# A change to a kernel

A Trainium2 kernel in Tile. Each change is traced through the code before it is run; then its result is given, and at the end why.

## The inputs

From the reference program:

~~~python
D_MODEL = 1024
BATCH = 1
SEQ = 256
DEPTH = 2
GRID_W = 64
CTX_LEN = 256
N_MIXERS = 3
N_MOD = 9
NORM_EPS = 1e-6
D_FF = 2816
FFT_GROUPS = 8
FFT_GROUP_W = D_MODEL // FFT_GROUPS
RET_HEADS = D_MODEL // 256
RET_DK = D_MODEL // RET_HEADS
RET_DV = 2 * RET_DK
RET_HK = RET_HEADS * RET_DK
RET_HV = RET_HEADS * RET_DV
RET_CHUNK = 128
ROPE_BASE = 10000.0
ROPE_FREQS = RET_DK // 4
S5_GROUP = 16
S5_GROUPS = D_MODEL // S5_GROUP
S5_STATE = 64
S5_DT_MIN = 0.001
S5_DT_MAX = 0.1
S5_C_STD = 0.5
N_FNET = (DEPTH + 2) // N_MIXERS
N_RET = (DEPTH + 1) // N_MIXERS
N_S5 = DEPTH // N_MIXERS
HEAD_DIM = 64
Q_BLOCK = 128
RWKV_HEADS = 8
RWKV_WIDTH = RWKV_HEADS * HEAD_DIM
RWKV_DECAY_RANK = 64
RWKV_ICLR_RANK = 64
RWKV_GATE_RANK = 128
RWKV_GN_EPS = 64e-5
NSA_Q_HEADS = 8
NSA_KV_GROUPS = 2
NSA_CMP_LEN = 32
NSA_CMP_STRIDE = 16
NSA_CMP_HIDDEN = 256
NSA_SEL_BLOCK = 64
NSA_SEL_TOPN = 16
NSA_WINDOW = 512
NSA_FORCE_SCORE = 1e9
SWA_Q_HEADS = 8
SWA_KV_HEADS = 2
SWA_WINDOW = 128
def setup_inputs(seed=0):
    out = dict(first_inputs(seed))
    for name, value in second_inputs(seed + 1).items():
        if name != "x":
            out[name + "_2"] = value
    return out
def setup_inputs(seed=0):
    import zlib
    import numpy as np
    out = dict(_drawn_inputs(seed))
    spreads = {}
    factors = {'norm_g': 2.728,
     'ln2_w_2': 3.001,
     'lnf_w_2': 2.851,
     'rwkv_k_k_2': 5.284,
     'rwkv_ln_w_2': 4.086,
     'rwkv_ln_b_2': 3.875,
     'nsa_pe_k_2': 6.996,
     'swa_sinks_2': 5.882}
    for name, (base, spread) in spreads.items():
        noise = np.random.default_rng([zlib.crc32(name.encode()), seed]).standard_normal(out[name].shape)
        drawn = base * np.exp(spread * noise) if base else spread * noise
        out[name] = jnp.asarray(drawn.astype(out[name].dtype))
    for name, factor in factors.items():
        out[name] = (out[name] * factor).astype(out[name].dtype)
    return out
~~~

## The kernel

This version passes the check below. Parts that the changes do not touch are left out, as marked.

~~~python
import math
from contextlib import ExitStack
import concourse.bass as bass
import concourse.tile as tile
from concourse import mybir
F32 = mybir.dt.float32
F32R = mybir.dt.float32r
I32 = mybir.dt.int32
U32 = mybir.dt.uint32
AF = mybir.ActivationFunctionType
ALU = mybir.AluOpType
AX = mybir.AxisListType
PSUM = bass.MemoryType.PSUM
DRAM = bass.MemoryType.DRAM
D = 1024
KC = 8
N = 256
EPS = 1e-6
def wtiles(w, cols):
    import numpy as np
    k, m = w.shape
    t = w.reshape(k // 128, 128, m // cols, cols).transpose(2, 1, 0, 3)
    return np.ascontiguousarray(t.reshape(m // cols, 128, k // 128 * cols))
def fmaj(v):
    import numpy as np
    t = np.asarray(v)
    t = t.reshape(t.shape[:-1] + (t.shape[-1] // 128, 128))
    return np.ascontiguousarray(np.moveaxis(t, -1, 0))
# ... lines 29 to 63 left out
    same = q[:, None] // 32 == q[None, :] // 32
# ... lines 65 to 81 left out
def layouts(a):
# ... lines 83 to 109 left out
    o["vecs"] = np.pad(v, ((0, 0), (0, 0), (0, 66 - v.shape[2])))
    o["low"] = np.concatenate([np.concatenate([a["rwkv_w2_2"], a["rwkv_a2_2"]], 1), a["rwkv_g2_2"]], 2)
    pe = np.stack([a["nsa_pe_k_2"], a["nsa_pe_v_2"]], 1)
    o["pe"] = pe.reshape(2, 2, 16, 128).transpose(0, 3, 1, 2)
# ... lines 114 to 121 left out
    o["wq"] = np.stack([wtiles(a["peer_wq_2"][i], 128) for i in range(2)])
    o["subk"] = a["peer_subkeys_2"].transpose(0, 4, 1, 2, 3).reshape(2, 128, 16, 128)
    o["ln2"] = a["ln2_w_2"].reshape(2, 8, 128).transpose(0, 2, 1)
    o["lnf"] = fmaj(a["lnf_w_2"])
    o["rel_bias"] = a["rel_bias_2"]
    for i in range(2):
# ... lines 128 to 130 left out
class Kern:
    def __init__(self, tc, I, out, tap=None, parts=3):
        self.parts = parts
        self.tc, self.nc, self.I, self.out = tc, tc.nc, I, out
        self._tap = tap
        self.n = 0
    def tap(self, name, ap):
        if self._tap is not None:
            self._tap(self, name, ap)
    def nm(self, s):
        self.n += 1
        return f"{s}_{self.n}"
    def t(self, pool, shape, tag, dt=F32, bufs=None):
        if bufs is None:
            return pool.tile(shape, dt, tag=tag, name=self.nm(tag))
        return pool.tile(shape, dt, tag=tag, name=self.nm(tag), bufs=bufs)
    def ps(self, tag="mm", shape=(128, 512)):
        bufs = self.banks[tag]
        return self.psum.tile(list(shape), F32, tag=tag, name=self.nm("ps" + tag), bufs=bufs)
    def load(self, pool, shape, tag, src, bufs=None, eng=None):
        x = self.t(pool, shape, tag, bufs=bufs)
        (eng or self.nc.sync).dma_start(out=x, in_=src)
        return x
    def split(self, src, hi, lo):
        self.nc.scalar.copy(out=hi, in_=src)
        self.nc.vector.tensor_tensor(out=lo, in0=src, in1=hi.bitcast(F32), op=ALU.subtract)
    def wsplit(self, src, cols, k=KC):
        raw = self.t(self.wp, [128, 2048], "wraw")
        self.nc.sync.dma_start(out=raw[:, : k * cols], in_=src)
        hi = self.t(self.wp, [128, 2048], "whi", F32R, bufs=2)
        lo = self.t(self.wp, [128, 2048], "wlo", F32R, bufs=2)
        self.split(raw[:, : k * cols], hi[:, : k * cols], lo[:, : k * cols])
        v = lambda x: x[:, : k * cols].rearrange("p (k c) -> p k c", k=k)
        return v(hi), v(lo)
    def mm3(self, out, wh, wl, xh, xl, first, last):
        mm = self.nc.tensor.matmul
        mm(out, lhsT=wh, rhs=xh, start=first, stop=False)
        mm(out, lhsT=wl, rhs=xh, start=False, stop=False)
        mm(out, lhsT=wh, rhs=xl, start=False, stop=last)
    def rinv(self, pool, h, nt, ones, nch, eps):
        nc = self.nc
        ps = self.ps("st")
        for c in range(nch):
            sq = self.t(pool, [128, 512], "sq", bufs=2)
            nc.scalar.activation(sq[:, :nt], h(c), AF.Square)
            nc.tensor.matmul(ps[:, :nt], lhsT=ones, rhs=sq[:, :nt], start=(c == 0), stop=(c == nch - 1))
        return self.rsqrt2(pool, ps[:, :nt], nt, eps)
    def rsqrt2(self, pool, v, nt, eps):
        nc = self.nc
        z = self.t(pool, [128, 512], "rz", bufs=1)
        w = self.t(pool, [128, 512], "rw", bufs=1)
        r = self.t(pool, [128, 512], "rr", bufs=1)
        nc.scalar.activation(z[:, :nt], v, AF.Abs_reciprocal_sqrt, bias=self.cst(eps))
        nc.vector.tensor_tensor(out=w[:, :nt], in0=z[:, :nt], in1=z[:, :nt], op=ALU.mult)
        nc.vector.scalar_tensor_tensor(out=w[:, :nt], in0=v, scalar=eps, in1=w[:, :nt], op0=ALU.add, op1=ALU.mult)
        nc.vector.scalar_tensor_tensor(out=r[:, :nt], in0=w[:, :nt], scalar=-3.0, in1=z[:, :nt], op0=ALU.add, op1=ALU.mult)
        return r[:, :nt]
    def cst(self, v):
        if v not in self.csts:
            x = self.cp.tile([128, 1], F32, tag=f"cst{len(self.csts)}", name=self.nm("cst"))
            self.nc.vector.memset(x, v)
            self.csts[v] = x
        return self.csts[v]
    def mods(self, l, i):
# ... lines 195 to 197 left out
        for s in need:
            ms.append(self.b1.tile([128, 8], F32, tag=f"m{l}_{i}_{s}", name=self.nm("m")))
        self.m[l, i] = ms
        def chunk(c):
            w = self.load(self.mp, [128, D], "wmod", self.I["w_modT"][l, i, c], bufs=3)
            for s in need:
                junk = self.t(self.mp, [128, D], "junk", bufs=1)
                nc.vector.scalar_tensor_tensor(out=junk, in0=w, scalar=1.0, in1=self.sc[s], op0=ALU.mult, op1=ALU.mult,
                                               accum_out=ms[s][:, c : c + 1])
            if c == 7:
                for s in need:
                    nc.vector.tensor_tensor(out=ms[s], in0=ms[s], in1=self.bmod[:, l, i, :], op=ALU.add)
                self.mod_done(l, i, need)
        return [lambda c=c: chunk(c) for c in range(8)]
    def mod_done(self, l, i, need):
        nc = self.nc
        for s in need:
            m = self.m[l, i][s]
            if i in (1, 4, 7):
                nc.vector.tensor_scalar(m, m, 1.0, -0.5, op0=ALU.add, op1=ALU.mult)
                nc.vector.tensor_tensor(out=m, in0=m, in1=self.ng[:, l, i // 3, :], op=ALU.mult)
            elif i in (2, 8):
                nc.vector.tensor_scalar(m, m, 0.5, None, op0=ALU.mult)
    def pump(self, n):
        for _ in range(n):
            if self.todo:
                self.todo.pop(0)()
# ... lines 225 to 238 left out
    def ffn(self, l, f, ns):
# ... lines 240 to 245 left out
        with tc.tile_pool(name=self.nm("ffn"), bufs=1) as fp:
            gh = self.t(fp, [128, 11, 512], "gh", F32R)
            gl = self.t(fp, [128, 11, 512], "gl", F32R)
            for half in range(2):
                for j in range(11):
                    wh, wl = self.wsplit(self.I["ffn_in"][2 * l + f, half * 11 + j], 256)
                    pa, pb = self.ps(), self.ps()
                    for c in range(KC):
                        for p, o in ((pa, 0), (pb, 128)):
                            self.mm3(p[:, :nt], wh[:, c, o : o + 128], wl[:, c, o : o + 128], xh[:, c, :nt], xl[:, c, :nt],
                                     c == 0, c == KC - 1)
                    sa = self.t(fp, [128, 512], "sa", bufs=2)
                    nc.scalar.activation(sa[:, :nt], pa[:, :nt], AF.Silu)
                    nc.vector.tensor_tensor(out=sa[:, :nt], in0=sa[:, :nt], in1=pb[:, :nt], op=ALU.mult)
                    self.split(sa[:, :nt], gh[:, j, :nt], gl[:, j, :nt])
# ... lines 261 to 268 left out
    def resid(self, p, gate, dc, ns):
        for s in range(ns):
            hs = self.h[:, dc, s * N : s * N + N]
            self.nc.vector.scalar_tensor_tensor(out=hs, in0=p[:, s * N : s * N + N], scalar=gate[s][:, dc : dc + 1], in1=hs,
                                                op0=ALU.mult, op1=ALU.add)
    def fourier(self, l):
        nc, tc = self.nc, self.tc
        xh, xl = self.xh, self.xl
        with tc.tile_pool(name="four", bufs=1) as fp:
            cw = self.load(fp, [128, 256], "cw", self.I["dft_w"])
            cn = self.load(fp, [128, 4, N], "cn", self.I["dft_n"].rearrange("p (a n) -> p a n", a=4))
            def group(k, u):
                pq = self.t(fp, [128, 4, 256], "pq", bufs=2)
                for half in range(2):
                    p = self.ps()
                    for j in range(2):
                        tt = 2 * half + j
                        nc.tensor.matmul(p[:, j * 256 : j * 256 + 256], lhsT=u[:, tt * 128 : tt * 128 + 128], rhs=cw,
                                         start=True, stop=True)
                    nc.scalar.copy(out=pq[:, 2 * half : 2 * half + 2, :], in_=p.rearrange("p (a n) -> p a n", a=2))
                f = self.ps()
# ... lines 290 to 329 left out
    def retention(self, l):
# ... lines 331 to 333 left out
        with tc.tile_pool(name="ret", bufs=1) as rp:
            lg = self.log_gamma(rp)
            rope = self.load(rp, [128, 4, N], "rope", self.I["rope"].rearrange("p (a n) -> p a n", a=4))
            dist = self.load(rp, [128, 4, 2, N], "dist", self.I["dist"].rearrange("p (a b n) -> p a b n", a=4, b=2))
            self.modnorm(l, 3, 2, lambda c, xn: self.split(xn, xh[:, c, :], xl[:, c, :]))
            def rotate(p, dst, par, scale):
                cs, sn = rope[:, 2 * par, :], rope[:, 2 * par + 1, :]
                a = self.t(rp, [128, N], "ra", bufs=2)
                b = self.t(rp, [128, N], "rb", bufs=2)
                stt(out=a, in0=p, scalar=scale, in1=cs, op0=ALU.mult, op1=ALU.mult)
                stt(out=b[0:64], in0=p[64:128], scalar=scale, in1=sn[64:128], op0=ALU.mult, op1=ALU.mult)
                stt(out=b[64:128], in0=p[0:64], scalar=scale, in1=sn[0:64], op0=ALU.mult, op1=ALU.mult)
                nc.gpsimd.tensor_tensor(out=dst, in0=a, in1=b, op=ALU.add)
            def project(hd):
                qT = self.t(rp, [128, 2, N], "qT", bufs=2)
                kT = self.t(rp, [128, 2, 512], "kT", bufs=2)
                V = self.t(rp, [128, 4, 512], "V", bufs=2)
                G = self.t(rp, [128, 4, N], "G", bufs=2)
# ... lines 352 to 384 left out
            def attend(hd, qT, kT, V, G):
                lf, lb = lg[:, hd : hd + 1], lg[:, 4 + hd : 5 + hd]
                M = self.t(rp, [128, 4, N], "M", bufs=2)
# ... lines 388 to 404 left out
                O = self.t(rp, [128, 4, N], "O", bufs=1)
# ... lines 406 to 425 left out
            def output(hd, oh, ol):
                for t in range(2):
                    wh, wl = self.wsplit(self.I["ret_out"][hd, t], 512, 4)
                    for o in range(4):
                        p = self.ps()
                        for c in range(4):
                            self.mm3(p[:, :N], wh[:, c, o * 128 : o * 128 + 128], wl[:, c, o * 128 : o * 128 + 128],
                                     oh[:, c, :], ol[:, c, :], c == 0, c == 3)
                        self.resid(p, self.m[l, 5], 4 * t + o, 1)
# ... lines 435 to 441 left out
    def block1(self):
        nc, tc, I = self.nc, self.tc, self.I
        self.k["ones_dv"] = self.load(self.b1, [128, 128], "ones_dv", I["ones_dv"])
        h = self.h = self.t(self.b1, [128, KC, 512], "h")
        nc.sync.dma_start(out=h[:, :, 0:N], in_=I["xT"])
        with tc.tile_pool(name="wp", bufs=3) as self.wp:
            mp = ExitStack()
            self.mp = mp.enter_context(tc.tile_pool(name="mp", bufs=1))
# ... lines 450 to 455 left out
            nc.sync.dma_start(out=h[:, :, N:], in_=I["ctxT"])
            self.bmod = self.load(self.b1, [128, 2, 9, 8], "bmod", I["b_mod"])
            self.ng = self.load(self.b1, [128, 2, 3, 8], "ng", I["norm_g"])
            self.xh = self.t(self.b1, [128, 8, 512], "xh", F32R)
            self.xl = self.t(self.b1, [128, 8, 512], "xl", F32R)
# ... lines 461 to 478 left out
            r = self.rinv(self.b1, lambda c: h[:, c, :N], N, self.k["ones_d"], KC, EPS)
            fg = self.load(self.b1, [128, 8], "fg", I["final_g"])
            nc.vector.tensor_scalar(fg, fg, -0.5, None, op0=ALU.mult)
        self.x = self.xs.enter_context(tc.tile_pool(name="xp", bufs=1, side="right")).tile([128, KC, N], F32, name="x_res")
# ... lines 483 to 486 left out
    def w2(self, src, cols, tag="w2"):
        x = self.t(self.p2, [128, 1024], tag, bufs=self.NW2 if tag == "w2" else 2)
        self.nc.sync.dma_start(out=x[:, :cols], in_=src)
        return x[:, :cols]
    def proj(self, src, a, n, rhs, tag="mm", wtag="w2"):
        out = []
        for g in range(0, n, 4):
            m = min(4, n - g)
            p = self.ps(tag)
            for q in range(m):
                w = self.w2(src[a + g + q], 1024, wtag).rearrange("p (k m) -> p k m", k=8)
                for c in range(KC):
                    self.nc.tensor.matmul(p[:, q * 128 : q * 128 + 128], lhsT=w[:, c], rhs=rhs[:, c, :], start=(c == 0), stop=(c == KC - 1))
            out.append((a + g, m, p.rearrange("p (c t) -> p c t", c=4)[:, :m, :]))
        return out
    def small(self, shape, tag, bufs=2):
        return self.t(self.p2, shape, tag, bufs=bufs)
    def rsq(self, v, eps, dst, z):
        nc = self.nc
        nc.scalar.activation(z, v, AF.Abs_reciprocal_sqrt, bias=self.cst(eps))
        nc.vector.tensor_tensor(out=dst, in0=z, in1=z, op=ALU.mult)
        nc.vector.scalar_tensor_tensor(out=dst, in0=v, scalar=eps, in1=dst, op0=ALU.add, op1=ALU.mult)
        nc.vector.scalar_tensor_tensor(out=dst, in0=dst, scalar=-3.0, in1=z, op0=ALU.add, op1=ALU.mult)
    def norm2(self, j, w, dst, tag="t4", ps="mm"):
        nc = self.nc
        X = self.x[:, :, j * 128 : j * 128 + 128]
        sq = self.t(self.p2, [128, 8, 128], tag, bufs=self.NT4 if tag == "t4" else 2)
        nc.scalar.activation(sq, X, AF.Square)
        ps = self.ps(ps)[:, :128]
        for c in range(KC):
            nc.tensor.matmul(ps, lhsT=self.k["ones_d"], rhs=sq[:, c, :], start=(c == 0), stop=(c == KC - 1))
        r = self.small([128, 128], "nr" + tag, 1)
        self.rsq(ps, EPS, r, self.small([128, 128], "nz" + tag, 1))
        for c in range(KC):
            nc.vector.scalar_tensor_tensor(out=dst[:, c, :], in0=X[:, c, :], scalar=w[:, c : c + 1], in1=r,
                                           op0=ALU.mult, op1=ALU.mult)
    def t4(self):
        x = self.t(self.p2, [128, 8, 128], "t4", bufs=self.NT4)
        return x[:, :4], x[:, 4:]
    def phase_a(self, l, j):
        nc, I = self.nc, self.I
# ... lines 528 to 530 left out
        mm = nc.tensor.matmul
        act = nc.scalar.activation
        if j == 0:
            self.layer_consts(l)
        L = self.lc
        uT = self.small([128, 8, 128], "uT", 1)
        self.norm2(j, L["ln1"], uT)
        self.tap(f"u{l}{j}", uT)
        RW = self.small([128, 14, 129], "RW", 1)
# ... lines 540 to 561 left out
        NQ = self.small([128, 4, 128], "NQ", 1)
# ... lines 563 to 569 left out
        SQ = self.small([128, 4, 128], "SQ", 1)
        nc.scalar.mul(SQ, p, 0.125)
        p = self.ps("mm")
# ... lines 573 to 576 left out
        V = self.small([128, 384], "V", 2)
        nc.vector.tensor_copy(V, p[:, :384])
        self.V = self.V + [V] if j else [V]
        GT = self.small([128, 8, 3], "GT", 1)
        act(GT, p[:, 384:408].rearrange("p (h b) -> p h b", h=8), AF.Sigmoid)
        OA = self.rwkv(l, j, RW)
        self.tap(f"oa{l}{j}", OA)
        OB, OC = NQ, SQ
# ... lines 585 to 587 left out
        MG = self.small([128, 8, 128], "MG", 1)
        GA = self.small([128, 8, 128], "GA", 1)
        for a, m, p in self.proj(I["w_f"][l], 27, 8, uT):
            act(GA[:, a - 27 : a - 23], p, AF.Sigmoid)
        for b, o in ((2, OC), (1, OB), (0, OA)):
            for q in range(2):
                if b:
                    sg = self.small([128, 4, 128], "sg", 1)
                    ((_, _, p),) = self.proj(I["w_f"][l], 27 + 8 * b + 4 * q, 4, uT)
                    act(sg, p, AF.Sigmoid)
                else:
                    sg = GA[:, 4 * q : 4 * q + 4]
                p = self.ps("mm")
                for d in range(4):
# ... lines 602 to 605 left out
                p = p.rearrange("p (d t) -> p d t", d=4)
                mg = MG[:, 4 * q : 4 * q + 4]
                if b == 2:
                    tt(out=mg, in0=sg, in1=p, op=ALU.mult)
                else:
                    tt(out=sg, in0=sg, in1=p, op=ALU.mult)
                    tt(out=mg, in0=mg, in1=sg, op=ALU.add)
        for a, m, p in self.proj(I["w_out"][l], 0, 8, MG):
            X = self.x[:, a : a + m, js]
            tt(out=X, in0=X, in1=p, op=ALU.add)
        self.tap(f"xa{l}{j}", self.x[:, :, js])
    def layer_consts(self, l):
        nc, I = self.nc, self.I
        v = self.load(self.p2, [128, 66], "lc", I["vecs"][l], bufs=2)
        off, d = 0, {}
        for name, n in (("ln1", 8), ("mu", 14), ("w0", 4), ("a0", 4), ("k_k", 4), ("k_a", 4), ("r_k", 4), ("ln_w", 4), ("ln_b", 4)):
            d[name] = v[:, off : off + n]
            off += n
        nc.vector.tensor_scalar(d["ln1"], d["ln1"], -0.5, None, op0=ALU.mult)
        nc.vector.tensor_scalar(d["ln_w"], d["ln_w"], -0.5, None, op0=ALU.mult)
        d["pe"] = self.load(self.p2, [128, 2, 16], "pe", I["pe"][l], bufs=1)
        d["cw2"] = self.load(self.p2, [128, 2, 2, 64], "cw2", I["cw2"][l], bufs=1)
        sk = self.small([128, 8], "sink", 1)
        nc.sync.dma_start(out=sk, in_=I["sinks"][l : l + 1, :].broadcast_to([128, 8]))
        d["sink"] = sk
        self.lc = d
    def rwkv(self, l, j, RW):
        nc, I, L = self.nc, self.I, self.lc
        tt, stt, ts = nc.vector.tensor_tensor, nc.vector.scalar_tensor_tensor, nc.vector.tensor_scalar
        mm = nc.tensor.matmul
        act = nc.scalar.activation
        B4 = [128, 4, 128]
        bc = lambda v: v[:, :, None].to_broadcast(B4)
        k = self.k
        d0, d1 = self.t4()
        d2, d3 = self.t4()
        for (a, m), d in zip(((12, 2), (4, 4), (0, 4), (8, 4)), (d0, d1, d2, d3)):
            tt(out=d[:, :m], in0=RW[:, a : a + m, 0:128], in1=RW[:, a : a + m, 1:129], op=ALU.subtract)
            for i in range(m):
                z = RW[:, a + i, 1:129]
                stt(out=z, in0=d[:, i], scalar=L["mu"][:, a + i : a + i + 1], in1=z, op0=ALU.mult, op1=ALU.add)
        r, kz, v = RW[:, 0:4, 1:129], RW[:, 4:8, 1:129], RW[:, 8:12, 1:129]
        wa, zg = RW[:, 12, 1:129], RW[:, 13, 1:129]
        th = self.small([128, 128], "th", 1)
        act(th[0:64], wa[0:64], AF.Tanh)
        act(th[64:128], wa[64:128], AF.Copy)
        sgz = self.small([128, 128], "sgz", 1)
        act(sgz, zg, AF.Sigmoid)
        low = self.w2(I["low"][l], 1024)
        pw, pa, pg = self.ps("mm"), self.ps("ch"), self.ps("mm")
        for f in range(4):
            fs = slice(f * 128, f * 128 + 128)
            mm(pw[:, fs], lhsT=low[0:64, fs], rhs=th[0:64], start=True, stop=True)
            mm(pa[:, fs], lhsT=low[64:128, fs], rhs=th[64:128], start=True, stop=True)
            mm(pg[:, fs], lhsT=low[:, 512 + f * 128 : 640 + f * 128], rhs=sgz, start=True, stop=True)
        lw, a = self.t4()
        for f in range(4):
            fs = slice(f * 128, f * 128 + 128)
            act(lw[:, f], pw[:, fs], AF.Sigmoid, bias=L["w0"][:, f : f + 1])
            act(a[:, f], pa[:, fs], AF.Sigmoid, bias=L["a0"][:, f : f + 1])
        g = self.small(B4, "rg", 1)
        nc.scalar.copy(out=g, in_=pg.rearrange("p (f t) -> p f t", f=4))
        cw, en = self.t4()
        for f in range(4):
            nc.vector.tensor_tensor_scan(cw[:, f], k["reset"], lw[:, f], 0.0, op0=ALU.mult, op1=ALU.add)
        tt(out=lw, in0=cw, in1=lw, op=ALU.subtract)
        EH = math.exp(-0.5)
        act(lw, lw, AF.Exp, scale=-EH)
        act(en, cw, AF.Exp, scale=EH)
        act(cw, cw, AF.Exp, scale=-EH)
        WC = self.small([128, 4, 4], "WC", 1)
        nc.vector.tensor_copy(WC, cw[:, :, 31::32])
        kk, sq = self.t4()
        tt(out=kk, in0=kz, in1=bc(L["k_k"]), op=ALU.mult)
        act(sq, kk, AF.Square)
        p = self.ps("mm")
        mm(p, lhsT=k["blk1"], rhs=sq.rearrange("p f t -> p (f t)"), start=True, stop=True)
        sm = sq.rearrange("p f t -> p (f t)")
        ts(sm, p, 1e-12, None, op0=ALU.max)
        rk, t = self.t4()
        rk = rk.rearrange("p f t -> p (f t)")
        self.rsq(sm, 0.0, rk, t.rearrange("p f t -> p (f t)"))
        stt(out=kk.rearrange("p f t -> p (f t)"), in0=rk, scalar=-0.5, in1=kk.rearrange("p f t -> p (f t)"), op0=ALU.mult, op1=ALU.mult)
        stt(out=t, in0=a, scalar=-1.0, in1=bc(L["k_a"]), op0=ALU.add, op1=ALU.mult)
        stt(out=kz, in0=t, scalar=1.0, in1=kz, op0=ALU.add, op1=ALU.mult)
        AR = self.small([128, 4, 2, 128], "AR", 1)
        tt(out=AR[:, :, 0, :], in0=lw, in1=kk, op=ALU.mult)
        tt(out=AR[:, :, 1, :], in0=cw, in1=r, op=ALU.mult)
        be, ka = self.small(B4, "be", 1), self.small(B4, "ka", 1)
        tt(out=a, in0=a, in1=kk, op=ALU.mult)
        tt(out=be, in0=a, in1=en, op=ALU.mult)
        tt(out=ka, in0=kz, in1=en, op=ALU.mult)
        Ld = self.small([128, 8, 32], "Ld", 1)
        for half in range(2):
            p = self.ps("mm").rearrange("p (h s) -> p h s", h=4)
            rs = slice(64 * half, 64 * half + 64)
            for f in range(4):
                mm(p[:, f], lhsT=AR[rs, f, 0, :], rhs=be[rs, f, :], start=True, stop=True)
            for c in range(4):
                cs = slice(32 * c, 32 * c + 32)
                tt(out=Ld[cs, half::2, :], in0=p[cs, :, cs], in1=k["low32"][cs, None, :].to_broadcast([32, 4, 32]),
                   op=ALU.mult)
        LP = self.t(self.p2, [128, 32, 32], "t4", bufs=self.NT4)
        src = Ld.rearrange("p h s -> p s h")[:, :, :, None].to_broadcast([128, 32, 8, 4])
        nc.vector.transpose(LP.rearrange("p a b -> p (a b)"), src)
        nc.vector.memset(LP.rearrange("p a b -> p (a b)")[:, 0::33], 1.0)
        TP = self.small([128, 32, 8], "TP", 1)
        nc.vector.tensor_copy(TP, k["negi"])
        for q in range(31, -1, -1):
            w = 32 - q
            tmp = self.small([128, 8, 32], "tmp", 2)
            tt(out=tmp[:, :, :w], in0=TP[:, q:, :].rearrange("p s t -> p t s"),
               in1=LP[:, q, q:][:, None, :].to_broadcast([128, 8, w]), op=ALU.mult)
            nc.vector.tensor_reduce(out=TP[:, q, :], in_=tmp[:, :, :w], axis=AX.X, op=ALU.add, negate=True)
        TQ = self.small([128, 8, 32], "TQ", 1)
        nc.vector.transpose(TQ.rearrange("p a b -> p (a b)"), TP.rearrange("p s t -> p t s"))
        TT = self.TT
        for c in range(4):
            cs = slice(32 * c, 32 * c + 32)
            nc.vector.tensor_copy(TT[cs, :, cs].rearrange("p h (u t) -> p h u t", u=4),
                                  TQ[cs].rearrange("p t (h u) -> p h u t", h=8))
        tm = []
        for i, s in enumerate((lambda f: AR[:, f, 0, :], lambda f: be[:, f, :], lambda f: ka[:, f, :], lambda f: v[:, f, :])):
            p = self.ps("mm")
            for f in range(4):
                nc.tensor.transpose(p[:, f * 128 : f * 128 + 128], s(f), k["ident"])
            x = self.small([128, 512], f"tm{i}", 1)
            nc.scalar.copy(out=x, in_=p)
            tm.append(x)
        At, Bt, Kt, Vt = tm
        LK = [self.t(self.p2, [128, 4, 2, 128], "t4", bufs=self.NT4) for _ in range(2)]
        for hf in range(2):
            rs = slice(64 * hf, 64 * hf + 64)
            for q in range(2):
                p = self.ps("mm")
                for i in range(2):
                    f = 2 * q + i
                    mm(p[:, i * 256 : i * 256 + 256], lhsT=ka[rs, f, :], rhs=AR[rs, f].rearrange("p b t -> p (b t)"), start=True, stop=True)
                tt(out=LK[hf][:, 2 * q : 2 * q + 2].rearrange("p h b t -> p h (b t)"), in0=p.rearrange("p (h t) -> p h t", h=2),
                   in1=k["up2"][:, None, :].to_broadcast([128, 2, 256]), op=ALU.mult)
        LB = self.t(self.p2, [128, 2, 4, 128], "t4", bufs=self.NT4)
        for hf in range(2):
            rs = slice(64 * hf, 64 * hf + 64)
            p = self.ps("mm")
            for f in range(4):
                mm(p[:, f * 128 : f * 128 + 128], lhsT=be[rs, f, :], rhs=AR[rs, f, 1, :], start=True, stop=True)
            tt(out=LB[:, hf], in0=p.rearrange("p (h t) -> p h t", h=4), in1=k["up2"][:, None, 128:].to_broadcast(B4), op=ALU.mult)
        p = self.ps("mm")
        for hd in range(8):
            mm(p[64 * (hd % 2) : 64 * (hd % 2) + 64, hd // 2 * 128 : hd // 2 * 128 + 128], lhsT=At[:, hd * 64 : hd * 64 + 64],
               rhs=TT[:, hd, :], start=True, stop=True)
        TA = self.small(B4, "TA", 1)
        nc.scalar.copy(out=TA, in_=p.rearrange("p (f t) -> p f t", f=4))
        p = self.ps("mm")
        for hd in range(8):
            mm(p[:, hd * 64 : hd * 64 + 64], lhsT=LK[hd % 2][:, hd // 2, 0, :], rhs=Vt[:, hd * 64 : hd * 64 + 64], start=True, stop=True)
        G = self.small([128, 512], "tm0", 1)
        nc.scalar.copy(out=G, in_=p)
        p = self.ps("mm")
        for hd in range(8):
            mm(p[:, hd * 64 : hd * 64 + 64], lhsT=TT[:, hd, :], rhs=G[:, hd * 64 : hd * 64 + 64], start=True, stop=True)
        TG = self.small([128, 512], "TG", 1)
        nc.scalar.mul(TG, p, -1.0)
        if j == 0:
            S = self.small(B4, "S", 2)
            nc.gpsimd.memset(S, 0.0)
        else:
            S = self.S
        SA = TG
        Y = self.small(B4, "Y", 1)
        for c in range(4):
            cs = slice(32 * c, 32 * c + 32)
            py = self.ps("ch")
            for f in range(4):
                mm(py[:, f * 32 : f * 32 + 32], lhsT=S[:, f, :], rhs=AR[:, f, 1, cs], start=True, stop=True)
            nc.scalar.copy(out=Y[:, :, cs], in_=py[:, :128].rearrange("p (f t) -> p f t", f=4))
            p1 = self.ps("ch")
            for f in range(4):
                mm(p1[cs, f * 128 : f * 128 + 128], lhsT=TA[:, f, cs], rhs=S[:, f, :], start=True, stop=True, tile_position=(0, 32 * c))
            stt(out=SA[cs], in0=p1[cs], scalar=-1.0, in1=TG[cs], op0=ALU.mult, op1=ALU.add)
            p2 = self.ps("ch")
            for f in range(4):
                fs = slice(f * 128, f * 128 + 128)
                mm(p2[:, fs], lhsT=Kt[cs, fs], rhs=Vt[cs, fs], start=True, stop=False, tile_position=(32 * c, 0))
                mm(p2[:, fs], lhsT=Bt[cs, fs], rhs=SA[cs, fs], start=False, stop=True, tile_position=(32 * c, 0))
            S2 = self.small(B4, "S", 2)
            tt(out=S2, in0=S, in1=p2.rearrange("p (f t) -> p f t", f=4), op=ALU.add)
            for f in range(4):
                stt(out=S2[:, f], in0=S2[:, f], scalar=WC[:, f, c : c + 1], in1=k["blk1"], op0=ALU.mult, op1=ALU.mult)
            S = S2
        self.S = S
        p = self.ps("mm")
        for hd in range(8):
            o = p[64 * (hd % 2) : 64 * (hd % 2) + 64, hd // 2 * 128 : hd // 2 * 128 + 128]
            mm(o, lhsT=Vt[:, hd * 64 : hd * 64 + 64], rhs=LK[hd % 2][:, hd // 2, 1, :], start=True, stop=False)
            mm(o, lhsT=SA[:, hd * 64 : hd * 64 + 64], rhs=LB[:, hd % 2, hd // 2, :], start=False, stop=True)
        tt(out=Y, in0=Y, in1=p.rearrange("p (f t) -> p f t", f=4), op=ALU.add)
        fl = lambda x: x.rearrange("p f t -> p (f t)")
        p = self.ps("mm")
        mm(p, lhsT=k["blk64"], rhs=fl(Y), start=True, stop=True)
        tt(out=fl(Y), in0=fl(Y), in1=p, op=ALU.subtract)
        sq, rr = self.t4()
        act(sq, Y, AF.Square)
        p = self.ps("mm")
        mm(p, lhsT=k["blk64"], rhs=fl(sq), start=True, stop=True)
        self.rsq(p, 64e-5, fl(rr), fl(sq))
        tt(out=Y, in0=Y, in1=rr, op=ALU.mult)
# ... lines 813 to 817 left out
        p = self.ps("mm")
        mm(p, lhsT=k["blk1"], rhs=fl(t), start=True, stop=True)
        t = t1
        tt(out=t, in0=v, in1=p.rearrange("p (f t) -> p f t", f=4), op=ALU.mult)
# ... lines 822 to 824 left out
    def nsa(self, l, j, NQ, SQ, GT, OB, OC):
        nc, I, L = self.nc, self.I, self.lc
        tt, stt, ts = nc.vector.tensor_tensor, nc.vector.scalar_tensor_tensor, nc.vector.tensor_scalar
        mm = nc.tensor.matmul
        act = nc.scalar.activation
        k = self.k
        kt = 128 * (j + 1)
# ... lines 832 to 834 left out
        for kv in range(2):
            LZ = self.small([128, 256], "LZ", 1)[:, : 32 * nb].rearrange("p (i g b) -> p i g b", i=16, g=2)
# ... lines 837 to 848 left out
            hid = self.small([16, 256], "hid", 1)
            act(hid[: 2 * nb], p[: 2 * nb, :256], AF.Gelu)
            p = self.ps("na")
            for c in range(2):
# ... lines 853 to 863 left out
        VC = self.small([16, 2, 64], "VC", 1)
# ... lines 865 to 869 left out
        PC = self.small([128, 8, 16], "PC", 1)
        pc = PC[:, :, :nbt]
        sh = [128, 8, nbt]
        for hf in range(2):
            rs = slice(64 * hf, 64 * hf + 64)
            p = self.ps("na")
            for f in range(4):
                mm(p[:, f * 16 : f * 16 + nbt], lhsT=NQ[rs, f, :], rhs=KC2[rs, f // 2, :nbt], start=True, stop=True)
            tt(out=pc[:, hf::2], in0=p[:, :64].rearrange("p (h b) -> p h b", h=4)[:, :, :nbt],
               in1=k["cmpm"][:, j, None, :nbt].to_broadcast([128, 4, nbt]), op=ALU.add)
# ... lines 880 to 882 left out
        tt(out=pc, in0=pc, in1=mx[:, :, None].to_broadcast(sh), op=ALU.subtract)
        act(pc, pc, AF.Exp)
        nc.vector.tensor_reduce(out=sm, in_=pc, axis=AX.X, op=ALU.add)
        ts(sm, sm, 1e-30, None, op0=ALU.max)
# ... lines 887 to 889 left out
        def cmp_t(half):
            x = self.small([16, 4, 128], "PCT", 1)
            p = self.ps("na")
            for q in range(4):
                nc.tensor.transpose(p[:nbt, q * 128 : q * 128 + 128], PC[:, 4 * half + q, :nbt], k["ident"])
            nc.scalar.copy(out=x[:nbt], in_=p[:nbt].rearrange("p (h t) -> p h t", h=4))
            return x
        def biases(q):
            x = self.small([128, 4, 256], "tb", 1)
            nc.sync.dma_start(out=x, in_=self.bias[q].rearrange("h t s -> t h s"))
            return x
        def softmax_pair(S, bias, extra):
            P = self.small([128, 2, N], "P", 2)
            st = self.small([128, 2], "mxp", 2)
            tt(out=P[:, :, :kt], in0=S, in1=bias, op=ALU.add)
            if extra is None:
                nc.vector.tensor_reduce(out=st, in_=P[:, :, :kt], axis=AX.X, op=ALU.max, negate=True)
            else:
                nc.vector.tensor_reduce(out=st, in_=P[:, :, :kt], axis=AX.X, op=ALU.max)
# ... lines 909 to 911 left out
            for b in range(2):
                act(P[:, b, :kt], P[:, b, :kt], AF.Exp, bias=st[:, b : b + 1], accum_out=su[:, b : b + 1])
            if extra is not None:
                tt(out=st, in0=st, in1=extra, op=ALU.add)
                act(st, st, AF.Exp)
                tt(out=su, in0=su, in1=st, op=ALU.add)
            else:
# ... lines 919 to 921 left out
        def transposed(P, su):
            p = self.ps("na").rearrange("p (b c t) -> p b c t", b=2, c=2)
            for b in range(2):
                dg = self.small([128, 128], "dg", 2)
                nc.scalar.activation(dg, k["ident"], AF.Copy, scale=su[:, b : b + 1])
                for c in range(nk):
                    mm(p[:, b, c, :], lhsT=P[:, b, c * 128 : c * 128 + 128], rhs=dg, start=True, stop=True)
            PT = self.small([128, 2, 2, 128], "PT", 2)
            nc.vector.tensor_copy(PT[:, :, :nk], p[:, :, :nk])
            return PT
        for hd in range(8):
# ... lines 933 to 936 left out
            s = self.ps("na")[:, : 2 * kt].rearrange("p (b t) -> p b t", b=2)
            mm(s, lhsT=NQ[rs, f, :], rhs=self.KD[rs, g, 0:2, :kt], start=True, stop=True)
            if hd % 4 == 0:
                tb, PCT = biases(hd // 4), cmp_t(hd // 4)
            P, su = softmax_pair(s, tb[:, hd % 4, None, N - kt :].to_broadcast([128, 2, kt]), None)
            tt(out=su, in0=su, in1=GT[:, hd, 1:3], op=ALU.mult)
            PT = transposed(P, su)
            o = po[rs, :128]
            for b in range(2):
                for c in range(nk):
                    mm(o, lhsT=self.V[c][:, b * 128 + g * 64 : b * 128 + g * 64 + 64], rhs=PT[:, b, c, :], start=(b == 0 and c == 0), stop=False)
            mm(o, lhsT=VC[:nbt, g, :], rhs=PCT[:nbt, hd % 4, :], start=False, stop=True)
            if hf:
                nc.scalar.copy(out=OB[:, f, :], in_=po[:, :128])
        for g in range(2):
            tb = biases(2 + g)
            po = self.ps("ch")
            for hf in range(2):
                rs = slice(64 * hf, 64 * hf + 64)
                s = self.ps("na")[:, : 2 * kt].rearrange("p (b t) -> p b t", b=2)
                for i in range(2):
                    mm(s[:, i, :], lhsT=SQ[rs, 2 * g + i, :], rhs=self.KD[rs, g, 2, :kt], start=True, stop=True)
                P, su = softmax_pair(s, tb[:, hf::2, N - kt :], L["sink"][:, 4 * g + hf : 4 * g + 4 : 2])
                PT = transposed(P, su)
                for i in range(2):
                    o = po[rs, i * 128 : i * 128 + 128]
                    for c in range(nk):
                        mm(o, lhsT=self.V[c][:, 256 + g * 64 : 256 + g * 64 + 64], rhs=PT[:, i, c, :], start=(c == 0), stop=(c == nk - 1))
            nc.scalar.copy(out=OC[:, 2 * g : 2 * g + 2, :], in_=po[:, :256].rearrange("p (f t) -> p f t", f=2))
    def phase_p(self, l, j):
        nc, I = self.nc, self.I
        js = slice(j * 128, j * 128 + 128)
        tt, stt, ts = nc.vector.tensor_tensor, nc.vector.scalar_tensor_tensor, nc.vector.tensor_scalar
        mm = nc.tensor.matmul
        act = nc.scalar.activation
        k = self.k
        ln2 = self.load(self.p2, [128, 8], "ln2", I["ln2"][l], bufs=2)
        ts(ln2, ln2, -0.5, None, op0=ALU.mult)
        zT = self.small([128, 8, 128], "zT", 2)
        self.norm2(j, ln2, zT, "z", "pp")
        z = self.small([128, D], "z", 2)
        for half in range(2):
            p = self.ps("pp")
            for c in range(4):
                nc.tensor.transpose(p[:, c * 128 : c * 128 + 128], zT[:, 4 * half + c, :], k["ident"])
            nc.scalar.copy(out=z[:, half * 512 : half * 512 + 512], in_=p)
        route = {}
        def routes(hp):
            ((_, _, p),) = self.proj(I["wq"][l], 4 * hp, 4, zT, "pp", "wq")
            Q = self.small([128, 4, 128], "Q", 1)
            nc.scalar.copy(out=Q, in_=p)
            SK = self.load(self.p2, [128, 4, 128], "SK", I["subk"][l, :, 4 * hp : 4 * hp + 4], bufs=2)
            p = self.ps("pp")
            for i in range(4):
                mm(p[:, i * 128 : i * 128 + 128], lhsT=Q[:, i, :], rhs=SK[:, i, :], start=True, stop=True)
            S = self.small([128, 4, 128], "Ssc", 1)
            nc.scalar.copy(out=S, in_=p.rearrange("p (i n) -> p i n", i=4))
            tv = self.small([128, 4, 16], "tv", 1)
            ti = self.small([128, 4, 16], "ti", 1)
            tu = self.t(self.p2, [128, 4, 16], "tu", U32, bufs=1)
            for i in range(4):
                self.top16(S[:, i, :], tv[:, i, :], tu[:, i, :])
            nc.vector.tensor_copy(ti, tu)
            for q in range(2):
                cand = self.small([128, 16, 16], "cand", 1)
                tt(out=cand, in0=tv[:, 2 * q, :, None].to_broadcast([128, 16, 16]), in1=tv[:, 2 * q + 1, None, :].to_broadcast([128, 16, 16]),
                   op=ALU.add)
                sc = self.small([128, 16], "sc", 2)
                fu = self.t(self.p2, [128, 16], "fu", U32, bufs=1)
                self.top16(cand.rearrange("p a b -> p (a b)"), sc, fu)
                ij = self.t(self.p2, [128, 2, 16], "ij", U32, bufs=1)
                ts(ij[:, 0, :], fu, 4, None, op0=ALU.logical_shift_right)
                ts(ij[:, 1, :], fu, 15, None, op0=ALU.bitwise_and)
                ijf = self.small([128, 2, 16], "ijf", 1)
                nc.vector.tensor_copy(ijf, ij)
                ii = self.small([128, 2, 16], "ii", 1)
                s3 = [128, 16, 16]
                for w in range(2):
                    oh = self.small(s3, "oh", 1)
                    tt(out=oh, in0=ijf[:, w, :, None].to_broadcast(s3), in1=k["iota16"][:, None, :].to_broadcast(s3), op=ALU.is_equal)
                    tt(out=oh, in0=oh, in1=ti[:, 2 * q + w, None, :].to_broadcast(s3), op=ALU.mult)
                    nc.vector.tensor_reduce(out=ii[:, w, :], in_=oh, axis=AX.X, op=ALU.add)
                ex = self.t(self.p2, [128, 16], "ex", I32, bufs=5)
                stt(out=ex, in0=ii[:, 0, :], scalar=128.0, in1=ii[:, 1, :], op0=ALU.mult, op1=ALU.add)
                ga = self.small([128, 16], "ga", 5)
                nm = self.small([128, 2], "nm", 2)
                ts(nm[:, 0:1], sc[:, 0:1], -1.0, None, op0=ALU.mult)
                act(ga, sc, AF.Exp, bias=nm[:, 0:1], accum_out=nm[:, 1:2])
                nc.vector.reciprocal(nm[:, 1:2], nm[:, 1:2])
                ts(ga, ga, nm[:, 1:2], None, op0=ALU.mult)
                route[2 * hp + q] = (ex, ga)
        def gather(tag, tab, ex, s):
            x = self.t(self.p2, [128, D], tag, bufs=self.NU if tag == "ug" else self.NV)
            nc.gpsimd.indirect_dma_start(out=x, out_offset=None, in_=I[tab],
                                         in_offset=bass.IndirectOffsetOnAxis(ap=ex[:, s : s + 1], axis=0))
            return x
        routes(0)
        def rest(ahead):
            py = [self.ps("py"), self.ps("py")]
            acc = None
            for hd in range(8):
                ex, ga = route.pop(hd)
                hv = self.small([128, 16], "hv", 2)
                for s in range(16):
                    u = gather("ug", f"peer_u{l}", ex, s)
                    stt(out=u, in0=u, scalar=1.0, in1=z, op0=ALU.mult, op1=ALU.mult, accum_out=hv[:, s : s + 1])
                act(hv, hv, AF.Gelu)
                tt(out=hv, in0=hv, in1=ga, op=ALU.mult)
                if hd % 2 == 0 and hd < 6:
                    routes(hd // 2 + 1)
                if hd == 5:
                    ahead()
                for s in range(16):
                    v = gather("vg", f"peer_v{l}", ex, s)
                    if s % 3 == 1:
                        if acc is None:
                            acc = self.small([128, D], "acc", 1)
                            ts(acc, v, hv[:, s : s + 1], None, op0=ALU.mult)
                        else:
                            stt(out=acc, in0=v, scalar=hv[:, s : s + 1], in1=acc, op0=ALU.mult, op1=ALU.add)
                        continue
                    dg = self.small([128, 128], "dgp", 2)
                    act(dg, k["ident"], AF.Copy, scale=hv[:, s : s + 1])
                    for half in range(2):
                        mm(py[half], lhsT=dg, rhs=v[:, half * 512 : half * 512 + 512], start=(hd == 0 and s == 0), stop=(hd == 7 and s == 15))
            y = acc
            for half in range(2):
                hs = slice(half * 512, half * 512 + 512)
                tt(out=y[:, hs], in0=y[:, hs], in1=py[half], op=ALU.add)
            for half in range(2):
                p = self.ps("py")
                for c in range(4):
                    nc.tensor.transpose(p[:, c * 128 : c * 128 + 128], y[:, (4 * half + c) * 128 : (4 * half + c) * 128 + 128], k["ident"])
                X = self.x[:, 4 * half : 4 * half + 4, js]
                tt(out=X, in0=X, in1=p.rearrange("p (c t) -> p c t", c=4), op=ALU.add)
            self.tap(f"xp{l}{j}", self.x[:, :, js])
        return rest
    def top16(self, v, out, idx):
        nc = self.nc
        nc.vector.max(out=out[:, 0:8], in_=v)
        nc.vector.max_index(out=idx[:, 0:8], in_max=out[:, 0:8], in_values=v)
        nc.vector.match_replace(out=v, in_to_replace=out[:, 0:8], in_values=v, imm_value=-3.0e38)
        nc.vector.max(out=out[:, 8:16], in_=v)
        nc.vector.max_index(out=idx[:, 8:16], in_max=out[:, 8:16], in_values=v)
    def final(self, j):
        nc = self.nc
        lnf = self.load(self.p2, [128, 8], "ln2", self.I["lnf"], bufs=2)
        nc.vector.tensor_scalar(lnf, lnf, -0.5, None, op0=ALU.mult)
        f = self.small([128, 8, 128], "zT", 2)
        self.norm2(j, lnf, f, "z", "pp")
        z = self.small([128, D], "z", 2)
        for half in range(2):
            p = self.ps("pp")
            for c in range(4):
                nc.tensor.transpose(p[:, c * 128 : c * 128 + 128], f[:, 4 * half + c, :], self.k["ident"])
            nc.scalar.copy(out=z[:, half * 512 : half * 512 + 512], in_=p)
        nc.sync.dma_start(out=self.out[0, j * 128 : j * 128 + 128, :], in_=z)
    NW2, NT4, NU, NV = 4, 4, 3, 3
    def block2(self):
        nc, tc, I = self.nc, self.tc, self.I
        with ExitStack() as es:
            dr = es.enter_context(tc.tile_pool(name="dr", bufs=1, space=DRAM))
            lines = dr.tile([16, 384], F32, name="lines")
            self.bias = dr.tile([4, 4, 128, N], F32, name="bias")
            with tc.tile_pool(name="rel", bufs=1) as rp:
                rb = self.load(rp, [32, 16], "rb", I["rel_bias"])
                oh = self.load(rp, [32, 384], "relhot", I["relhot"])
                rm = self.load(rp, [16, 384], "relmask", I["relmask"])
                p = self.ps("mm")
                nc.tensor.matmul(p[:16, :384], lhsT=rb, rhs=oh, start=True, stop=True)
                nc.vector.tensor_tensor(out=rm, in0=rm, in1=p[:16, :384], op=ALU.add)
                nc.sync.dma_start(out=lines, in_=rm)
                diag = bass.AP(lines.tensor, lines.offset + 127, [[384, 16], [-1, 128], [1, N]])
                nc.sync.dma_start(out=self.bias.rearrange("q h t s -> (q h) t s"), in_=diag)
            self.p2 = es.enter_context(tc.tile_pool(name="p2", bufs=1))
            for nme, w in (("blk1", 128), ("blk64", 128), ("low32", 32), ("up2", 256), ("reset", 128), ("iota16", 16)):
                self.k[nme] = self.load(self.p2, [128, w], nme, I[nme])
            self.k["negi"] = self.load(self.p2, [128, 32, 8], "negi", I["negi"])
            self.k["cmpm"] = self.load(self.p2, [128, 2, 16], "cmpm", I["cmpm"])
            self.TT = self.t(self.p2, [128, 8, 128], "TT")
            nc.gpsimd.memset(self.TT, 0.0)
            steps = [(0, 0), (0, 1), (1, 0), (1, 1)]
            steps = [(0, 0), (0, 1), (1, 0), (1, 1)]
            self.phase_a(0, 0)
            rest = self.phase_p(0, 0)
            for i, (l, j) in enumerate(steps):
                box = []
                if i < 3:
                    self.phase_a(*steps[i + 1])
                    rest(lambda: box.append(self.phase_p(*steps[i + 1])))
                else:
                    rest(lambda: None)
                if l == 1:
                    self.final(j)
                rest = box.pop() if box else None
    def run(self):
        nc, tc, I = self.nc, self.tc, self.I
        with ExitStack() as es:
            self.xs = es.enter_context(ExitStack())
            self.cp = es.enter_context(tc.tile_pool(name="cp", bufs=1))
            self.csts, self.m, self.k = {}, {}, {}
            for nme in ("ones_d", "ident"):
                self.k[nme] = self.load(self.cp, [128, 128], nme, I[nme])
            for v in (EPS, 64e-5, 0.0):
                self.cst(v)
            if self.parts & 1:
                self.banks = {"mm": 6, "st": 2}
                with tc.tile_pool(name="b1", bufs=1) as self.b1, tc.tile_pool(name="ps1", bufs=1, space=PSUM) as self.psum:
                    self.block1()
            else:
                self.x = self.t(self.cp, [128, KC, N], "x")
                nc.sync.dma_start(out=self.x, in_=I["x1T"])
            self.banks = {"mm": 2, "ch": 1, "na": 2, "pp": 1, "py": 2}
            if self.parts & 2:
                with tc.tile_pool(name="ps2", bufs=1, space=PSUM) as self.psum:
                    self.block2()
_OUTS = [((1, N, D), "float32")]
def kernel(**inputs):
# ... lines 1155 to 1161 left out
    arrays, I = {}, {}
    for name, a in arr.items():
        arrays[f"in_{name}_dram"] = a
        I[name] = nc.dram_tensor(f"in_{name}_dram", a.shape, _mybir.dt.from_np(a.dtype), kind="ExternalInput").ap()
    out = nc.dram_tensor("out_0_dram", _OUTS[0][0], F32, kind="ExternalOutput").ap()
# ... lines 1167 to 1171 left out
~~~

## The check

Each version is built for the chip and then run in the instruction-level simulator with its race detector on. The run must end, and the outputs must be finite and agree with the reference within bounds. A version can fail by a data race, a semaphore race, a deadlock, NaN or inf, wrong values, a read of memory that it has not written, or a refusal by the build. The simulator fills memory that was never written with NaN and refuses most reads of bytes that still belong to an earlier tile. Tile gives a tile its slot at its first write; tiles of one tag take their slots in the order in which the code first writes them, while other ready work may be reordered; a deadlock over slots is found when the kernel is built.

## Change 1, to the kernel above

~~~diff
--- before.py
+++ after.py
@@ -646,18 +646,15 @@
                 stt(out=z, in0=d[:, i], scalar=L["mu"][:, a + i : a + i + 1], in1=z, op0=ALU.mult, op1=ALU.add)
         r, kz, v = RW[:, 0:4, 1:129], RW[:, 4:8, 1:129], RW[:, 8:12, 1:129]
         wa, zg = RW[:, 12, 1:129], RW[:, 13, 1:129]
-        th = self.small([128, 128], "th", 1)
-        act(th[0:64], wa[0:64], AF.Tanh)
-        act(th[64:128], wa[64:128], AF.Copy)
-        sgz = self.small([128, 128], "sgz", 1)
-        act(sgz, zg, AF.Sigmoid)
+        act(wa[0:64], wa[0:64], AF.Tanh)
+        act(zg, zg, AF.Sigmoid)
         low = self.w2(I["low"][l], 1024)
         pw, pa, pg = self.ps("mm"), self.ps("ch"), self.ps("mm")
         for f in range(4):
             fs = slice(f * 128, f * 128 + 128)
-            mm(pw[:, fs], lhsT=low[0:64, fs], rhs=th[0:64], start=True, stop=True)
-            mm(pa[:, fs], lhsT=low[64:128, fs], rhs=th[64:128], start=True, stop=True)
-            mm(pg[:, fs], lhsT=low[:, 512 + f * 128 : 640 + f * 128], rhs=sgz, start=True, stop=True)
+            mm(pw[:, fs], lhsT=low[0:64, fs], rhs=wa[0:64], start=True, stop=True)
+            mm(pa[:, fs], lhsT=low[64:128, fs], rhs=wa[64:128], start=True, stop=True)
+            mm(pg[:, fs], lhsT=low[:, 512 + f * 128 : 640 + f * 128], rhs=zg, start=True, stop=True)
         lw, a = self.t4()
         for f in range(4):
             fs = slice(f * 128, f * 128 + 128)
@@ -713,7 +710,7 @@
         nc.vector.tensor_copy(TP, k["negi"])
         for q in range(31, -1, -1):
             w = 32 - q
-            tmp = self.small([128, 8, 32], "tmp", 2)
+            tmp = self.small([128, 8, 32], "tmp", 1)
             tt(out=tmp[:, :, :w], in0=TP[:, q:, :].rearrange("p s t -> p t s"),
                in1=LP[:, q, q:][:, None, :].to_broadcast([128, 8, w]), op=ALU.mult)
             nc.vector.tensor_reduce(out=TP[:, q, :], in_=tmp[:, :, :w], axis=AX.X, op=ALU.add, negate=True)
@@ -972,7 +969,7 @@
         k = self.k
         ln2 = self.load(self.p2, [128, 8], "ln2", I["ln2"][l], bufs=2)
         ts(ln2, ln2, -0.5, None, op0=ALU.mult)
-        zT = self.small([128, 8, 128], "zT", 2)
+        zT = self.small([128, 8, 128], "zT", 1)
         self.norm2(j, ln2, zT, "z", "pp")
         z = self.small([128, D], "z", 2)
         for half in range(2):
@@ -985,7 +982,7 @@
             ((_, _, p),) = self.proj(I["wq"][l], 4 * hp, 4, zT, "pp", "wq")
             Q = self.small([128, 4, 128], "Q", 1)
             nc.scalar.copy(out=Q, in_=p)
-            SK = self.load(self.p2, [128, 4, 128], "SK", I["subk"][l, :, 4 * hp : 4 * hp + 4], bufs=2)
+            SK = self.load(self.p2, [128, 4, 128], "SK", I["subk"][l, :, 4 * hp : 4 * hp + 4], bufs=1)
             p = self.ps("pp")
             for i in range(4):
                 mm(p[:, i * 128 : i * 128 + 128], lhsT=Q[:, i, :], rhs=SK[:, i, :], start=True, stop=True)
@@ -1080,18 +1077,18 @@
         nc.vector.max_index(out=idx[:, 8:16], in_max=out[:, 8:16], in_values=v)
     def final(self, j):
         nc = self.nc
-        lnf = self.load(self.p2, [128, 8], "ln2", self.I["lnf"], bufs=2)
+        lnf = self.load(self.p2, [128, 8], "lnf", self.I["lnf"], bufs=1)
         nc.vector.tensor_scalar(lnf, lnf, -0.5, None, op0=ALU.mult)
-        f = self.small([128, 8, 128], "zT", 2)
-        self.norm2(j, lnf, f, "z", "pp")
-        z = self.small([128, D], "z", 2)
+        f = self.small([128, 8, 128], "MG", 1)
+        self.norm2(j, lnf, f)
+        z = self.small([128, 8, 128], "GA", 1).rearrange("p c t -> p (c t)")
         for half in range(2):
-            p = self.ps("pp")
+            p = self.ps("mm")
             for c in range(4):
                 nc.tensor.transpose(p[:, c * 128 : c * 128 + 128], f[:, 4 * half + c, :], self.k["ident"])
             nc.scalar.copy(out=z[:, half * 512 : half * 512 + 512], in_=p)
         nc.sync.dma_start(out=self.out[0, j * 128 : j * 128 + 128, :], in_=z)
-    NW2, NT4, NU, NV = 4, 4, 3, 3
+    NW2, NT4, NU, NV = 4, 4, 4, 4
     def block2(self):
         nc, tc, I = self.nc, self.tc, self.I
         with ExitStack() as es:
~~~

### Trace

1. The diff, in order.
 - `rwkv`: tiles `th` and `sgz` go. Tanh and Sigmoid now write in place into rows 12 and 13 of `RW`; three matmuls take `wa[0:64]`, `wa[64:128]`, `zg`.
 - `tmp`: 2 slots to 1.
 - `phase_p`: `zT` 2 to 1.
 - `routes`: `SK` 2 to 1.
 - `final`: `lnf` gets its own tag with 1 slot. `f` moves from tag `zT` to `MG`, `z` from tag `z` to `GA`, `norm2` takes its defaults (`t4`, `mm`), and the transposes use bank tag `mm`.
 - `NU, NV`: 3 to 4 each.

2. In-place rows, values. `wa = RW[:, 12, 1:129]` is [128,128]. Tanh overwrites partitions 0-63. Formerly `th[64:128]` was a plain `AF.Copy` of `wa[64:128]`, so the raw rows carry the same numbers. `pw` needs tanh on 0-63, `pa` the raw 64-127, `pg` sigmoid of `zg`; each operand is what its product had before. Stationary and moving operands start together: `low[64:128]` with `wa[64:128]` at 64, the others at 0. Row step is 129 words, so row 12 column 1 starts at byte 4*(12*129+1) = 6196, a multiple of 4. That meets the element alignment the Trainium skill states in "SBUF — State Buffer". The free extent is 128 unit-step elements, fully written: `stt(out=z, ...)` ran for a=12, i=0 and 1 in the first trip of the `zip`.

3. Does the overwrite destroy the shift carry? Column 0 for j=1 must come from column 128 of j=0's unmixed projections. The lines that keep it (540-561) are left out. However, `stt(out=z, ..., in1=z)` already overwrote column 128 of rows 12 and 13 with the mixed value in the passing code, before Tanh. A carry read after that point would already have been wrong, so it must be taken earlier; the new writes come later than the mix. Printed reads of `RW` afterwards are `r`, `kz`, `v`, rows 0-11. Lines 813-817 and 822-824 are left out; none of the printed lines names `wa` or `zg` again.

4. Ordering of the in-place writes: VectorE mix, ScalarE activation, TensorE read, all on tracked tile accesses of `RW`. Tile draws these dependencies, and the next `RW` of bufs 1 waits on the matmul readers as it waits on readers of rows 0-11. Input and output of each activation cover exactly the same elements, one read per write, so no shifted overlap exists.

5. `tmp` at one slot. q=31: w=1, `tt` writes `tmp[:, :, :1]`, the reduce reads it into `TP[:, 31]`. q=30: w=2, the new tile needs the slot; the previous tile's only reader is that reduce, earlier in code. q=15 uses 16 columns, q=0 all 32. Each trip reads only the `:w` it wrote. The serial chain through `TP[:, q:, :]` existed already. No tile outlives its trip, so no slot is needed by something later.

6. `zT` at one slot: is any old `zT` still read when the next is written? It is captured by `routes`. `routes(0)` runs inside `phase_p`. In `rest`, hd=0 gives routes(1), hd=2 routes(2), hd=4 routes(3); hd=6 is barred by `hd < 6`. `ahead()` is called at hd=5, and there `phase_p(*steps[i + 1])` writes the next `zT`. All four projections of the old one precede it. Trips i=0,1,2 agree; i=3 passes `lambda: None`. `final` no longer takes a `zT`, so only these four tiles share the slot, one after another.

7. Tag `z` still has 2 slots and serves both `sq` of `norm2(..., "z", "pp")` and `z`. At hd=5 the old `z` is live for hd=6,7; the new `sq` takes the other slot and is free after 8 matmuls; the new `z` follows into it. The old `z` is released at hd=7. `final` now stays out of that tag, which removes two claimants and adds none.

8. `SK` at one slot: each `SK` is loaded and read by four matmuls within one `routes`. The load for hp=1 waits for those of hp=0, whose inputs `Q` and `SK` come from earlier lines. On the sync queue that load stands behind earlier loads only, so no wait points forward.

9. `final` in `MG`, `GA`, `t4`, `mm`. It is called at i=2 after `phase_a(1,1)`, `rest` and `phase_p(1,1)`, and at i=3 after `rest`. Could phase_a's `MG` or `GA` be live? `MG`'s last reader is `proj(I["w_out"][l], 0, 8, MG)` and `GA`'s is the b=0 merge, both inside `phase_a`. No `phase_a` runs between final(0) and final(1), and final(1)'s tiles wait for final(0)'s transposes and output DMA, which are earlier in code. All `t4` tiles end in `phase_a` as well; `norm2` takes one of four, plus `nrt4` and `nzt4` of one slot each, as `phase_a` itself does.

10. `f` is [128,8,128], the shape of `MG`. `norm2` writes all eight chunks, then the transposes read `f[:, 4*half+c, :]`. `GA` regrouped `p (c t)` is 1024 contiguous words; the copies write 0-511 and 512-1023 before the DMA reads all. `ps("mm")` has two banks: the norm sum takes one, then two transpose banks rotate, each released by `nc.scalar.copy`. `lnf` is loaded, scaled by -0.5 and read under its own name. The bytes written to `self.out` are the same expression as before.

11. `ug` and `vg` at four slots: each gather is consumed in its own trip, so an extra slot only deepens prefetch. The indirect gather itself is unchanged.

12. Space. Added: 2 x 4096 for `ug` and `vg`, 32 for `lnf` = 8224 bytes. Freed: `th` 512, `sgz` 512, `tmp` 1024, `zT` 4096, `SK` 2048 = 8192. Net is 32 bytes per partition before any padding. Printed `p2` tiles, with `KD` unseen, come near 190 KiB before the change; `x_res` and constants add about 9 KiB. The total cannot be formed, since tiles in `nsa` and `phase_a` are left out. Only a margin under a few dozen bytes would be exceeded.

13. Weighing. No stale reader, forward slot wait or illegal operand turned up. The riskiest new access is the in-place activation on `RW`; it is closed by the earlier in-place `stt(out=z, ...)`, which already consumed the raw row, and by no later printed read. The one-slot `zT` is closed by `if hd % 2 == 0 and hd < 6` standing before `if hd == 5`. The remaining doubt is the 32 bytes of growth against a margin that cannot be seen. The forecast is a pass.

Verdict before the run: it passes the check (chance of passing: 88 in 100).

### Result

The version passed the check.

## Why change 1 passed

A near version deadlocked:

~~~text
DeadlockException: Deadlock detected!
Tile wq_4784_26655 (needed by I-26656, InstDMACopy from kernel.py::489) is waiting for a slot of tag 'wq' of pool 'p2' (bufs=2); all of that tag's slots are held by wq_4782_26635, wq_4783_26645.
Tile SK_4910_27208 (needed by I-27209, InstDMACopy from kernel.py::152) is waiting for a slot of tag 'SK' of pool 'p2' (bufs=1); all of that tag's slots are held by SK_4787_26677.
Tile zT_4754_26509 (needed by I-26527, InstTensorScalarPtr from kernel.py::521) is waiting for a slot of tag 'zT' of pool 'p2' (bufs=1); all of that tag's slots are held by zT_4594_25810.
[cut]
~~~

From that version to this one:

~~~diff
--- before.py
+++ after.py
@@ -1078,11 +1078,11 @@
     def final(self, j):
         nc = self.nc
-        lnf = self.load(self.p2, [128, 8], "ln2", self.I["lnf"], bufs=2)
+        lnf = self.load(self.p2, [128, 8], "lnf", self.I["lnf"], bufs=1)
         nc.vector.tensor_scalar(lnf, lnf, -0.5, None, op0=ALU.mult)
-        f = self.small([128, 8, 128], "zT", 1)
-        self.norm2(j, lnf, f, "z", "pp")
-        z = self.small([128, D], "z", 2)
+        f = self.small([128, 8, 128], "MG", 1)
+        self.norm2(j, lnf, f)
+        z = self.small([128, 8, 128], "GA", 1).rearrange("p c t -> p (c t)")
         for half in range(2):
-            p = self.ps("pp")
+            p = self.ps("mm")
             for c in range(4):
                 nc.tensor.transpose(p[:, c * 128 : c * 128 + 128], f[:, 4 * half + c, :], self.k["ident"])
~~~

The place closest to breaking is `final(0)`. It runs after `ahead()` has made the `zT` of step (1, 1), and before `rest` of (1, 1) issues `routes(1)` to `routes(3)`, which still read that `zT` through `proj(I["wq"][l], 4 * hp, 4, zT, "pp", "wq")`.

With one `zT` slot, the near version's `f = self.small([128, 8, 128], "zT", 1)` waits for those reads. Its transposes take `p = self.ps("pp")`, and `pp` has one bank. Tiles of one tag are first written in code order, so the later `routes` cannot take `pp` before the transposes that need `f`. That closes the cycle.

The message fits: `zT_4754_26509` waits on `zT_4594_25810`, and the `wq` and `SK` slots are held by work that cannot finish. It does not name the callers, but `nm` numbers the tiles in code order: the printed code makes 160 names from the `zT` of `phase_p(1, 1)` to that of `final(0)`, and 4754 - 4594 is 160.

Here `f = self.small([128, 8, 128], "MG", 1)`, `z` in `GA` and `p = self.ps("mm")` use tags whose earlier tiles end inside `phase_a`, and no `rest` writes them. The one-slot `zT` then has only `phase_p` as claimant, and `if hd % 2 == 0 and hd < 6` puts its last `routes` ahead of `ahead()` at `hd == 5`. In the passing kernel before the change, `"zT", 2` gave `final` a second slot. The rule comes from the message and from Tile's order within a tag.

The trace in hindsight. Steps 6 and 9 decided it: step 6 with "`final` no longer takes a `zT`", step 9 with the ends of `MG` and `GA` in `phase_a`.

Step 5 is false at "q=15 uses 16 columns": `w = 32 - q` gives 17.

Step 8 is false at "stands behind earlier loads only": `nc.sync.dma_start(out=self.out[0, ...], in_=z)` in `final(0)` is a store on the same queue, written before `rest` of (1, 1). It also waits on nothing later.

The 32-byte net in step 12 recounts: 8224 against 8192. "come near 190 KiB" holds for the printed tiles alone; the left-out ones kept the total open, and the pass settles that the build found room. Step 3 rested on left-out lines for the shift carry; the pass settles it for the simulator. A chip run is not run.

To carry over. When a tag is cut to one slot, list every function that writes it, and check in code order that all uses of the old tile, including those in a closure called later, precede the next first write; otherwise check whether those uses depend on the waiting code, as through another tag that it takes first.
